# A change to a kernel

A Trainium2 kernel in raw Bass. Each change is traced through the code before it is run; then its result is given, and at the end why.

## The inputs

From the reference program:

~~~python
D_MODEL = 1024
BATCH = 1
SEQ = 256
DEPTH = 1
N_META = 16
EPS = 1e-6
BLOCK = 128
D_RNN = D_MODEL
RG_BLOCKS = 8
RG_BS = D_RNN // RG_BLOCKS
CONV_W = 4
RG_C = 8.0
MLA_HEADS = 16
Q_LORA = 384
KV_LORA = 256
QK_NOPE = 64
QK_ROPE = 32
V_DIM = 64
ROPE_BASE = 10000.0
PEER_HEADS = 8
PEER_NKEYS = 128
PEER_EXPERTS = PEER_NKEYS * PEER_NKEYS
PEER_QDIM = 256
PEER_TOPK = 16
IN_SIZES = (D_RNN, D_RNN, Q_LORA, KV_LORA, QK_ROPE, D_MODEL, D_MODEL)
IN_SPLITS = tuple(int(s) for s in np.cumsum(IN_SIZES)[:-1])
D_IN = int(sum(IN_SIZES))
DEPTH_2 = 2
N_A_LAYERS = DEPTH_2 // 2
N_B_LAYERS = DEPTH_2 - N_A_LAYERS
D_FF = ((8 * D_MODEL // 3) + 127) // 128 * 128
CONV_WIDTH = 31
HEAD_DIM = 128
N_HEADS = D_MODEL // HEAD_DIM
MOBA_BLOCK = 256
MOBA_TOPK = 3
Q_CHUNK = 32
RMS_EPS = 1e-6
LN_EPS = 1e-5
MACARON_WEIGHT = 0.5
NEG_INF = -1e30
_drawn_inputs = setup_inputs
def setup_inputs(seed=0):
    out = dict(first_inputs(seed))
    for name, value in second_inputs(seed + 1).items():
        if name != "x":
            out[name + "_2"] = value
    return out
def setup_inputs(seed=0):
    import zlib
    import numpy as np
    out = dict(_drawn_inputs(seed))
    spreads = {}
    factors = {'norm1_g': 3.36,
     'rg_ba': 8.0,
     'rg_bx': 6.246,
     'q_norm_g': 6.457,
     'kv_norm_g': 6.664,
     'final_g': 4.05,
     'ffn_norm_post_2': 3.606,
     'mix_norm_pre_2': 3.025,
     'mix_norm_post_2': 2.845,
     'conv_ln_b_2': 2.671,
     'kv_norm_2': 4.657,
     'norm2_g': 5.156,
     'conv_b_in_2': 4.89,
     'conv_b_dw_2': 3.556}
    for name, (base, spread) in spreads.items():
        noise = np.random.default_rng([zlib.crc32(name.encode()), seed]).standard_normal(out[name].shape)
        drawn = base * np.exp(spread * noise) if base else spread * noise
        out[name] = __import__('jax').numpy.asarray(drawn.astype(out[name].dtype))
    for name, factor in factors.items():
        out[name] = (out[name] * factor).astype(out[name].dtype)
    return out
~~~

## The kernel

This version passes the check below. Parts that the changes do not touch are left out, as marked.

~~~python
from contextlib import ExitStack
import numpy as np
import concourse.bass as bass
from concourse import mybir
ACT = mybir.ActivationFunctionType
ALU = mybir.AluOpType
AX = mybir.AxisListType
BF16 = mybir.dt.bfloat16
F32 = mybir.dt.float32
F32R = mybir.dt.float32r
I32 = mybir.dt.int32
U32 = mybir.dt.uint32
D = 1024
NC = D // 128
NMETA = 16
NX = 256
T = NMETA + NX
# ... lines 18 to 21 left out
PH, PK, NKEY = 8, 16, 128
CW, DWW = 4, 31
SLAB = 8
NRAW, NSPLIT = 3, 4
# ... lines 26 to 48 left out
class Queue:
    def __init__(self, engine, sem):
        self.e, self.sem, self.n, self.seen = engine, sem, 0, {}
    def __call__(self, ins):
        ins.then_inc(self.sem, 1)
# ... lines 54 to 57 left out
    def wait(self, *tokens):
        for sem, value in tokens:
            if value > self.seen.get(id(sem), 0):
                self.seen[id(sem)] = value
                self.e.wait_ge(sem, value)
class Program:
    def __init__(self, nc, stream):
# ... lines 65 to 68 left out
        self.V = Queue(nc.vector, sem("s_dve"))
        self.A = Queue(nc.scalar, sem("s_act"))
        self.P = Queue(nc.tensor, sem("s_pe"))
        self.G = Queue(nc.gpsimd, sem("s_pool"))
        self.S = Queue(nc.sync, sem("s_sp"))
        self.order = []
        self.PS = self.ctx.enter_context(nc.psum_tensor("PS", [128, 8, 512], F32))
        self.free = [[] for _ in range(8)]
        self.cnt = 0
    def sb(self, name, shape, dt=F32, ctx=None, side="left"):
        return (ctx or self.ctx).enter_context(self.nc.sbuf_tensor(name, shape, dt, side=side))
# ... lines 80 to 89 left out
    def bank(self, b):
        assert self.free[b] is not None, b
        self.P.wait(*self.free[b])
        self.free[b] = None
        return self.PS[:, b, :]
# ... lines 95 to 113 left out
    def split_lo(self, s):
        hi, lo = self.whi[s % NSPLIT], self.wlo[s % NSPLIT]
# ... lines 116 to 158 left out
    def mm(self, out, l, r, start, stop):
        return self.nc.tensor.matmul(out, l, r, start=start, stop=stop, skip_group_check=True)
    def mm3(self, out, l, r, start=True, stop=True):
        self.mm(out, l[0], r[0], start, False)
        self.mm(out, l[0], r[1], False, False)
        return self.mm(out, l[1], r[0], False, stop)
    def wmm(self, out, name, k, c, x, start, stop, want=False):
        w = self.tile(name, k, c)
        ins = self.mm3(out, w, x, start, stop)
# ... lines 168 to 171 left out
    def wmm_row(self, outs, name, k, cols, x, after_hi, after_lo, start, stop):
# ... lines 173 to 182 left out
        for out, (w, end) in zip(outs, tiles):
            ins = self.mm(out, w[0], x[1], False, stop)
# ... lines 185 to 189 left out
    def act(self, out, in_, func, after=(), **kw):
        self.A.wait(*after)
        return self.A(self.nc.scalar.activation(out, in_, func, **kw))
    def tt(self, out, a, b, op, after=()):
        self.V.wait(*after)
        return self.V(self.nc.vector.tensor_tensor(out, a, b, op))
# ... lines 196 to 200 left out
    def stt(self, out, a, s, b, op0, op1, after=()):
        self.V.wait(*after)
        return self.V(self.nc.vector.scalar_tensor_tensor(out, a, s, b, op0, op1))
    def lo(self, lo, src, hi, after=()):
        return self.tt(lo, src, hi.bitcast(F32), ALU.subtract, after)
    def colsum(self, b, blocks, n):
        return ColSum(self, b, blocks, n)
    def pool_sum(self, c, x, after):
# ... lines 209 to 211 left out
        G = self.G
        if c == 1:
            x0, t0 = self.acc_first
            G.wait(self.acc_read, *t0, *after)
        else:
            x0 = self.acc
            G.wait(self.acc_tok, *after)
        self.acc_tok = G(self.nc.gpsimd.tensor_tensor(self.acc, x0, x, ALU.add))
    def spread(self, b, col, blocks, after):
        ps = self.bank(b)
        self.P.wait(*after)
        for i, (c0, n) in enumerate(blocks):
            ins = self.mm(ps[:, c0:c0 + n], col[0:n, i:i + 1].broadcast_to([n, 128]), self.ident[0:n, 0:n], i == 0, True)
# ... lines 225 to 230 left out
        self.free[sums.b] = [t]
# ... lines 232 to 241 left out
        self.free[cs.b] = [ta]
# ... lines 243 to 246 left out
    def scale_split(self, xs, gs, rb, tmps, his, los, after=()):
        toks, late = [], None
        for x, g, tmp, hi, lo in zip(xs, gs, tmps, his, los):
            t = self.stt(tmp, x, g, rb, ALU.mult, ALU.mult, after=after)
            th = self.act(hi, tmp, ACT.Copy, after=[t, *after])
            if late:
                toks.append(self.lo(*late))
            late = (lo, tmp, hi, [th])
        toks.append(self.lo(*late))
        return toks
class AllSum:
    def __init__(self, pr, b, n, width):
        self.pr, self.b, self.n, self.i, self.width = pr, b, n, 0, width
        self.ps = pr.bank(b)[:, 0:width]
    def add(self, x, after):
        self.pr.P.wait(*after)
        self.ins = self.pr.mm(self.ps, self.pr.ones, x, self.i == 0, self.i == self.n - 1)
        self.i += 1
    def done(self):
        assert self.i == self.n
        return self.pr.P(self.ins)
class ColSum:
    def __init__(self, pr, b, blocks, n):
        self.pr, self.b, self.blocks, self.n, self.i = pr, b, blocks, n, 0
        self.ps = pr.bank(b)
    def add(self, x, after):
        pr = self.pr
        pr.P.wait(*after)
        for j, (c0, n) in enumerate(self.blocks):
            self.ins = pr.mm(self.ps[0:n, j:j + 1], x[:, c0:c0 + n], pr.ones[:, 0:1],
                             self.i == 0 and j == 0, self.i == self.n - 1)
        self.i += 1
    def done(self):
        assert self.i == self.n
        return self.pr.P(self.ins)
    def spans(self):
        out = []
        for j, (c0, n) in enumerate(self.blocks):
# ... lines 285 to 291 left out
def build(nc, stream, params, consts, xt, mt, keys, out, stop=None):
    pr = Program(nc, stream)
    V, A, P, G, S = pr.V, pr.A, pr.P, pr.G, pr.S
    sb, act, tt, ts, stt, lo = pr.sb, pr.act, pr.tt, pr.ts, pr.stt, pr.lo
# ... lines 296 to 300 left out
    pr.ones, pr.ident = ones[:, :], con[:, :]
    pr.std = sb("std", [128, 8])[:, :]
    pr.rcol = sb("rcol", [128, 8])[:, :]
    pr.junk = sb("junk", [128, 1])[:, :]
    pr.acc = sb("acc", [128, NX])[:, :]
# ... lines 306 to 309 left out
    X = [H[:, c, NMETA:T] for c in range(NC)]
    col = lambda name, c: par[:, PCOL[name] + c:PCOL[name] + c + 1]
    pr.spread_tok = pr.acc_read = P.last()
    t_x = [pr.load(H[:, 2 * i:2 * i + 2, NMETA:T], xt[:, 2 * i:2 * i + 2, :]) for i in range(4)]
    t_m = pr.load(H[:, :, 0:NMETA], mt, A)
    t_par = pr.load(par[:, :], params, A)
    t_con = pr.load(con[:, :], consts["ident"], A)
# ... lines 317 to 323 left out
    def finish():
        V.wait(*[q.last() for q in (V, A, P, G)])
        t = V(vec.memset(pr.std[:, 0:1], 0.0))
        S.wait(t)
        t = pr.load(out, H[:, :, NMETA:T])
# ... lines 329 to 339 left out
def block1(pr, env):
    nc, V, A, P, G, S = pr.nc, pr.V, pr.A, pr.P, pr.G, pr.S
    act, tt, ts, stt, lo = pr.act, pr.tt, pr.ts, pr.stt, pr.lo
# ... lines 343 to 345 left out
    sb = lambda name, shape, dt=F32: pr.sb(name, shape, dt, ctx)
    nh, nl = sb("nh", [128, NC, T], F32R), sb("nl", [128, NC, T], F32R)
    R = sb("R", [128, NC, T])
    XR = sb("XR", [128, NC, CW - 1 + T])
    XC = sb("XC", [128, NC, T])
    kvh, kvl = sb("kvh", [128, 2, T], F32R), sb("kvl", [128, 2, T], F32R)
    qnh, qnl = sb("qnh", [128, 3, NX], F32R), sb("qnl", [128, 3, NX], F32R)
    Kh, Kl = sb("Kh", [128, 4, T], F32R), sb("Kl", [128, 4, T], F32R)
    qs = sb("qs", [128, 2, NX])
# ... lines 355 to 361 stand in the diff
    flat = gate[0][:, :, :].rearrange("p c t -> p (c t)")
    ckv = flat[:, 0:2 * T].rearrange("p (c t) -> p c t", c=2)
    cq = flat[:, 2 * T:2 * T + 3 * NX].rearrange("p (c t) -> p c t", c=3)
    kr = gate[1][0:32, :, :].rearrange("p c t -> p (c t)")[:, 0:3 * T].rearrange("p (c t) -> p c t", c=3)
    krh, krl = Vh[0:32, 2, 0:T], Vl[0:32, 2, 0:T]
    at_xc = [0, T, D, D + T, 0, T, D - T, 2 * D - T]
    xch, xcl = ([v[:, :, :].rearrange("p c t -> p (c t)")[:, o:o + T] for o in at_xc] for v in (Vh, Vl))
    small = sb("small", [128, 64])
# ... lines 370 to 380 left out
    for c in range(NC):
        if c % 2:
            t = tt(R[:, c, :], H[:, c, :], H[:, c, :], ALU.mult, after=[env["t_x"][c // 2]])
        else:
            t = act(R[:, c, :], H[:, c, :], ACT.Square, after=[env["t_x"][c // 2]])
        cs.add(R[:, c, :], [t])
# ... lines 387 to 391 left out
    ntok = pr.scale_split([H[:, c, :] for c in range(NC)], [col("g1", c) for c in range(NC)], rb,
                          [R[:, c, :] for c in range(NC)], [nh[:, c, :] for c in range(NC)],
                          [nl[:, c, :] for c in range(NC)], after=[rt])
    n1 = [(nh[:, c, :], nl[:, c, :]) for c in range(NC)]
    n1x = [(nh[:, c, NMETA:T], nl[:, c, NMETA:T]) for c in range(NC)]
    lam = env["par"][:, PCOL["lam"]:PCOL["lam"] + NC]
    def on_pool(out, a, b, op0, op1=None, s2=None):
        G.wait(G.last())
# ... lines 400 to 405 stand in the diff
    on_pool(ls[:, 1, :], lam, 0.0, ALU.max)
    t = on_pool(ls[:, 1, :], ls[:, 0, :], ls[:, 1, :], ALU.subtract)
    t = act(ls[:, 2, :], ls[:, 1, :], ACT.Exp, after=[t])
    pr.ready_for(ACT.Sqrt)
    G.wait(t)
    t = on_pool(ls[:, 3, :], ls[:, 2, :], 2.0, ALU.add)
    V.wait(t)
    t = V(vec.reciprocal(ls[:, 4, :], ls[:, 3, :]))
    G.wait(t)
    on_pool(ls[:, 5, :], ls[:, 2, :], ls[:, 4, :], ALU.mult)
    on_pool(ls[:, 6, :], ls[:, 5, :], ls[:, 5, :], ALU.mult)
    on_pool(ls[:, 7, :], ls[:, 6, :], 1.0 / 19, ALU.mult, ALU.add, 1.0 / 17)
    for n in (15, 13, 11, 9, 7, 5, 3, 1):
        on_pool(ls[:, 7, :], ls[:, 7, :], ls[:, 6, :], ALU.mult)
        on_pool(ls[:, 7, :], ls[:, 7, :], 1.0 / n, ALU.add)
    on_pool(ls[:, 7, :], ls[:, 7, :], ls[:, 5, :], ALU.mult)
    on_pool(ls[:, 7, :], ls[:, 7, :], -2.0, ALU.mult)
    on_pool(ls[:, 8, :], ls[:, 7, :], ls[:, 0, :], ALU.add)
# ... lines 424 to 426 left out
    banks = [pr.bank(b) for _, _, b in first]
# ... lines 428 to 433 left out
    def project_xr(m):
        b = (2, 0, 6)[m % 3]
        ps = pr.bank(b)[:, 0:T]
        for k in range(NC):
            t = pr.wmm(ps, "xr", k, m, n1[k], k == 0, k == NC - 1, want=k == NC - 1)
        t_x = act(XR[:, m, CW - 1:], ps, ACT.Copy, after=[t])
        t = act(XC[:, m, :], ps, ACT.Identity, after=[t], scale=col("cw", (CW - 1) * NC + m), bias=col("cb", m))
        pr.free[b] = [t]
# ... lines 442 to 448 left out
    t = tt(kr[:, 0, :], banks[2][0:32, 0:T], ktab[0:32, :], ALU.mult, after=[done[2]])
    t = tt(kr[:, 1, :], banks[2][32:64, 0:T], ktab[32:64, :], ALU.mult)
    pr.free[2] = [t]
    t_krs = tt(kr[:, 2, :], kr[:, 0, :], kr[:, 1, :], ALU.add, after=[t])
    for m in range(2):
        V.wait(sqt[m])
        pr.free[m] = [V(vec.tensor_copy(ckv[:, m, :], banks[m][:, 0:T]))]
# ... lines 456 to 461 left out
    for m in range(2):
        kvs.add(R[:, m, :], [sqt[m]])
    for m in range(3):
        qsum.add(R[:, 2 + m, 0:NX], [sqt[2 + m]])
# ... lines 466 to 471 left out
    def latents():
# ... lines 473 to 479 left out
        high = lambda js, toks: [act(job[4], job[3], ACT.Copy, after=[t]) for job, t in zip(js, toks)]
        def low(js, toks):
            for (x, g, rb, r, hi, low, to, rt), t in zip(js, toks):
                to.append(lo(low, r, hi, [t]))
        tk = scale(jobs[:2])
        pr.free[4] = [tk[-1]]
        yield
        tq = scale(jobs[2:])
        pr.free[5] = [tq[-1]]
        th, tkr = high(jobs[:2], tk), act(krh, kr[:, 2, :], ACT.Copy, after=[t_krs])
# ... lines 490 to 492 left out
        th = high(jobs[2:], tq)
        t_kr.append(lo(krl, kr[:, 2, :], krh, [tkr]))
# ... lines 495 to 497 left out
    rope_jobs = [(q, dst, src) for dst, src in ((Kh, krh), (Kl, krl)) for q in (64, 96)]
    rope = {}
    def place_rope():
        if rope_jobs:
            q, dst, src = rope_jobs.pop(0)
            G.wait(t_kr[0 if src is krh else 1], G.last())
            rope["t"] = G(nc.gpsimd.tensor_copy(dst[q:q + 32, :, :], src.bitcast(F32).unsqueeze(1).broadcast_to([32, 4, T])))
# ... lines 505 to 510 left out
    def gates(m):
# ... lines 512 to 514 left out
        ps = pr.bank(br)[:, 0:T]
        tr = pr.wmm(ps, "rg_wa", m, 0, xc, True, True, want=True)
        t = act(R[:, m, :], ps, ACT.Sigmoid, after=[tr, qtok[-1], kvtok[-1]], bias=col("ba", m))
        pr.free[br] = [t]
        ps = pr.bank(bi)[:, 0:T]
        ti = pr.wmm(ps, "rg_wx", m, 0, xc, True, True, want=True)
        gtok["pe", m] = ti
        wait = [ti] + ([gtok["ix", m - 2]] if m >= 2 else [])
        ti = act(isig[:, m % 2, :], ps, ACT.Sigmoid, after=wait, bias=col("bx", m))
        pr.free[bi] = [ti]
        G.wait(ti, gtok["x", m], G.last())
        gtok["ix", m] = G(nc.gpsimd.tensor_tensor(XC[:, m, :], XC[:, m, :], isig[:, m % 2, :], ALU.mult))
        gtok["r", m] = t
    def split_xc(m):
        wait = [gtok["c", m]] + ([gtok["pe", m - 4]] if m in (4, 5) else [])
        th = act(xch[m], XC[:, m, :], ACT.Copy, after=wait)
        gtok["x", m] = lo(xcl[m], XC[:, m, :], xch[m], [th, *wait])
    ktok, qtk, s_done = {}, {}, {}
    def project_k(h):
        b = 3 if h else 7
        ps = pr.bank(b)[:, 0:T]
# ... lines 536 to 538 left out
        for j in range(2):
            s = (h + j) % 4
            wait = [t] + ([s_done[h + j - 4]] if h + j >= 4 else [])
            th = act(Kh[0:64, s, :], ps[64 * j:64 * j + 64, :], ACT.Copy, after=wait)
            ktok[h + j] = lo(Kl[0:64, s, :], ps[64 * j:64 * j + 64, :], Kh[0:64, s, :], [th, *wait])
        pr.free[b] = [ktok[h + 1]]
    def project_q(h):
        b = 2 if h > 1 else 7
        ps = pr.bank(b)[:, 0:NX]
# ... lines 548 to 550 left out
        wait = [s_done[h - 2]] if h >= 2 else []
        t = tt(qs[:, h % 2, :], ps, qtab[:, :], ALU.mult, after=[t, t_qt, *([qtk[h - 2]] if h >= 2 else [])])
        pr.free[b] = [t]
        qtk["s"] = t, wait
    def split_q(h):
        t, wait = qtk["s"]
        th = act(qh[:, h % 2, :], qs[:, h % 2, :], ACT.Copy, after=[t, *wait])
        qtk[h] = lo(ql[:, h % 2, :], qs[:, h % 2, :], qh[:, h % 2, :], [th, *wait])
    for m in range(NC):
# ... lines 560 to 568 left out
        for k in range(CW - 1):
            t = stt(XC[:, m, :], XR[:, m, k:k + T], col("cw", k * NC + m), XC[:, m, :], ALU.mult, ALU.add,
# ... lines 571 to 583 left out
    vt = {}
    vbank = {(0, 0): 0, (1, 0): 1, (2, 0): 3, (0, 1): 7, (1, 1): 2, (2, 1): 6}
    def project_v(g):
        for k in range(2):
            w = pr.tile("ukv_v", k, 4 * g, 4)
            for i, (c0, n) in enumerate(TB):
                if k == 0:
                    vt["ps", i, g] = pr.bank(vbank[i, g])
                x = kvn[k]
                ins = pr.mm3(vt["ps", i, g][0:n, :], (x[0][:, c0:c0 + n], x[1][:, c0:c0 + n]), w, k == 0, k == 1)
            t = pr.tile_end(ins) or P(ins)
        vt["pe", g] = t
    def split_v(g):
        for i in ((1, 0, 2) if g else (0, 1, 2)):
            n = TB[i][1]
            ps = vt["ps", i, g][0:n, :]
            c = slice(512 * g, 512 * g + 512)
            th = act(Vh[0:n, i, c], ps, ACT.Copy, after=[vt["pe", g], gtok["pe", NC - 1 if g else NC - 3], rope["t"]])
            vt["v"] = lo(Vl[0:n, i, c], ps, Vh[0:n, i, c], [th])
            pr.free[vbank[i, g]] = [vt["v"]]
    fill = {"m": 0, "k": 0}
    names = ["gr", "g_rnn", "g_att"]
    def filler(n):
        for _ in range(n):
# ... lines 608 to 611 left out
            if k == 0:
                fill["ps"] = pr.bank(b)[:, 0:NX]
            t = pr.wmm(fill["ps"], names[m // NC], k, m % NC, n1x[k], k == 0, k == NC - 1, want=k == NC - 1)
            fill["k"] = k + 1
            if k == NC - 1:
                t = act(gate[m // NC][:, m % NC, :], fill["ps"], ACT.Copy, after=[t])
                pr.free[b] = [t]
                fill["m"], fill["k"], fill["tok", m // NC] = m + 1, 0, t
    seg, seen = [NX, T], [NMETA + 128, T]
    ptok = {}
    def scores(h):
        P.wait(qtk[h], ktok[h], rope["t"])
        for i in range(2):
            n = seg[i]
            ps = pr.bank(4 + i)[:, 0:n]
            c = slice(128 * i, 128 * i + 128)
            ins = pr.mm3(ps, (qh[:, h % 2, c], ql[:, h % 2, c]), (Kh[:, h % 4, 0:n], Kl[:, h % 4, 0:n]))
            s_done[h, i] = P(ins)
        s_done[h] = s_done[h, 1]
    def softmax(h):
        out = []
        wait = [ptok["T", h - 2]] if h >= 2 else []
        for i in range(2):
            n, s = seen[i], Sm[:, h % 2, i, 0:seen[i]]
            mn, sm, rc = (small[:, 8 * (2 * (h % 2) + i) + j:8 * (2 * (h % 2) + i) + j + 1] for j in range(3))
            V.wait(s_done[h, i], t_mk, *wait)
            t = V(vec.tensor_tensor_reduce(s, pr.PS[:, 4 + i, 0:n], mask[:, i, 0:n], 1.0, 3e38, ALU.add, ALU.min, mn))
# ... lines 639 to 642 left out
        for te, s, sm, rc, n, i in out:
            V.wait(te)
            t = V(vec.reciprocal(rc, sm))
            ptok["p", h, i] = ts(s, s, rc, None, ALU.mult, after=[t])
        yield
    def transposes(h):
        P.wait(ptok["p", h, 0], ptok["p", h, 1], t_sm0)
        b6, b3 = pr.bank(6), pr.bank(3)
        for c in range(2):
            for i in range(2):
                nc.tensor.transpose(b6[:, 256 * c + 128 * i:256 * c + 128 * i + 128],
                                    Sm[:, h % 2, i, 128 * c:128 * c + 128], pr.ident)
# ... lines 655 to 674 stand in the diff
        th = act(oh[r, h // 2, :], ps[r, 0:256], ACT.Copy, after=[t])
        ptok["o", h] = lo(ol[r, h // 2, :], ps[r, 0:256], oh[r, h // 2, :], [th])
        pr.free[7] = [ptok["o", h]]
    def rnn(h):
        A.wait(t_ls)
        if h < NC:
            m = h
            tt_ = act(XR[:, m, 0:T], R[:, m, :], ACT.Tanh, after=[gtok["r", m], gtok["c", m]], scale=ls[:, 9, m:m + 1])
            ta = act(R[:, m, :], R[:, m, :], ACT.Exp, after=[tt_], scale=ls[:, 8, m:m + 1])
            gtok["a", m] = ta
        if 0 < h <= NC:
            m = h - 1
            t = tt(isig[:, m % 2, :], R[:, m, :], R[:, m, :], ALU.mult, after=[gtok["a", m], gtok["ix", NC - 1]])
            gtok["s"] = stt(XR[:, m, 0:T], isig[:, m % 2, :], 1.0, XR[:, m, 0:T], ALU.add, ALU.mult, after=[t])
        if h == NC:
            gtok["q"] = act(XR[:, :, 0:T], XR[:, :, 0:T], ACT.Sqrt, after=[gtok["s"]])
        for m in ([h - NC - 1] if NC < h < HEADS1 else []) + ([NC - 1] if h == HEADS1 - 1 else []):
            t = tt(XC[:, m, :], XC[:, m, :], XR[:, m, 0:T], ALU.mult, after=[gtok["q"]])
            V.wait(t)
            gtok["h"] = V(vec.tensor_tensor_scan(XR[:, m, 0:T], R[:, m, :], XC[:, m, :], 0.0, ALU.mult, ALU.add))
# ... lines 695 to 745 left out
    for m in range(NC):
        b = m % 6
        ps = pr.bank(b)[:, 0:NX]
        for k in range(NC):
            P.wait(ptok["o", 2 * k], ptok["o", 2 * k + 1])
            t = pr.wmm(ps, "w_attn_out", k, m, (oh[:, k, :], ol[:, k, :]), k == 0, k == NC - 1, want=k == NC - 1)
        t = tt(gate[2][:, m, :], ps, gate[2][:, m, :], ALU.mult, after=[t, gtk[2, m // 2]])
        pr.free[b] = [t]
        t = tt(gate[0][:, m, :], gate[0][:, m, :], XR[:, m, NMETA:T], ALU.mult, after=[gtk[0, m // 2], gtok["h"]])
        th = act(nh[:, m, 0:NX], gate[0][:, m, :], ACT.Copy, after=[t, last_n1])
        if m:
            hrt.append(lo(*late))
        late = (nl[:, m, 0:NX], gate[0][:, m, :], nh[:, m, 0:NX], [th])
    hrt.append(lo(*late))
    att_read = P.last()
    mtok = []
    for m in range(NC):
        b = (m + 2) % 6
        ps = pr.bank(b)[:, 0:NX]
# ... lines 765 to 767 left out
        t = tt(gate[1][:, m, :], ps, gate[1][:, m, :], ALU.mult, after=[t, gtk[1, m // 2]])
        pr.free[b] = [t]
        t = tt(gate[1][:, m, :], gate[1][:, m, :], gate[2][:, m, :], ALU.add, after=[t])
        th = act(oh[:, m, :], gate[1][:, m, :], ACT.Copy, after=[t, att_read])
        mtok.append(lo(ol[:, m, :], gate[1][:, m, :], oh[:, m, :], [th]))
    xt = []
    for m in range(NC):
        b = (m + 4) % 6
        ps = pr.bank(b)[:, 0:NX]
# ... lines 777 to 779 left out
        xt.append(tt(X[m], X[m], ps, ALU.add, after=[t]))
        pr.free[b] = [xt[-1]]
    pr.xtok = xt
    ctx.close()
    pr.fence()
def norm_x(pr, X, xtok, sq, gs, eps, dst, rb, after=()):
    cs = pr.allsum(6, NC)
    for c in range(NC):
        t = pr.act(sq[:, c, :], X[c], ACT.Square, after=[xtok[c], *after])
        cs.add(sq[:, c, :], [t])
# ... lines 790 to 795 left out
def peer(pr, env):
    nc, V, A, P, G, S = pr.nc, pr.V, pr.A, pr.P, pr.G, pr.S
    act, tt, ts, stt, lo = pr.act, pr.tt, pr.ts, pr.stt, pr.lo
    X, col, consts, eps6, keys = env["X"], env["col"], env["consts"], env["eps6"], env["keys"]
    vec = nc.vector
    NU = 2 * PH
    right = ExitStack()
    left = ExitStack()
    cact = pr.sb("act", [128, NKEY * NX], F32, right, side="right")
# ... lines 805 to 807 left out
    SCR = NKEY // 2
# ... lines 809 to 813 left out
    sc = scr(2 * NU * NKEY).rearrange("p (a u n) -> p a u n", a=2, u=NU)
    t12 = scr(2 * NU * PK).rearrange("p (a u n) -> p a u n", a=2, u=NU)
    i12 = scr(2 * NU * PK, U32).rearrange("p (a u n) -> p a u n", a=2, u=NU)
    f12 = scr(2 * NU * PK).rearrange("p (a u n) -> p a u n", a=2, u=NU)
# ... lines 818 to 820 left out
    top = scr(NU * PK).rearrange("p (u n) -> p u n", u=NU)
    sel = scr(NU * PK, U32).rearrange("p (u n) -> p u n", u=NU)
    sab = [scr(NU * PK, U32).rearrange("p (u n) -> p u n", u=NU) for _ in range(2)]
    fab = [scr(NU * PK).rearrange("p (u n) -> p u n", u=NU) for _ in range(2)]
    hot = scr(4 * PK * PK).rearrange("p (u j a) -> p u j a", u=4, j=PK)
    iab = [scr(NU * PK).rearrange("p (u n) -> p u n", u=NU) for _ in range(2)]
    gs = scr(NU * PK).rearrange("p (u n) -> p u n", u=NU)
    gsum = scr(NU)
    io128 = scr(NKEY)
    io16 = io128[:, 0:PK]
    kraw = scr(2 * NKEY).rearrange("p (a n) -> p a n", a=2)
    sqs = cact[:, 0:NC * NX].rearrange("p (c t) -> p c t", c=NC)
    assert at[0] <= NKEY * NX
    n2tok = norm_x(pr, X, pr.xtok, sqs, [[col("g2", c) for c in range(NC)]], eps6, [(nh, nl, sqs)],
# ... lines 835 to 848 stand in the diff
    def stage1(a, m):
        us = [m, PH + m]
        t = {}
        for u in us:
            V.wait(tok["sc", a, m])
            t[u] = V(vec.max(t12[:, a, u, 0:8], sc[:, a, u, :]))
        for u in us:
            V.wait(t[u])
            V(vec.max_index(i12[:, a, u, 0:8], t12[:, a, u, 0:8], sc[:, a, u, :]))
        yield
        for j, u in enumerate(us):
            V.wait(tok.get(("rep", j), t[u]))
            t[u] = V(vec.match_replace(rep[j], t12[:, a, u, 0:8], sc[:, a, u, :], -3.0e38))
        for j, u in enumerate(us):
            V.wait(t[u])
            t[u] = V(vec.max(t12[:, a, u, 8:16], rep[j]))
        for j, u in enumerate(us):
# ... lines 866 to 868 left out
    def stage2():
        t_f = V(vec.tensor_copy(f12[:, :, :, :], i12[:, :, :, :]))
        yield
        for u0 in range(0, NU, 2):
            us = [u0, u0 + 1]
            t = {}
            for j, u in enumerate(us):
                c4 = cand[j].rearrange("p (a b) -> p a b", a=PK)
                t[j] = tt(c4, t12[:, 0, u, :].unsqueeze(2).broadcast_to([128, PK, PK]),
                          t12[:, 1, u, :].unsqueeze(1).broadcast_to([128, PK, PK]), ALU.add, after=[V.last()])
            for j, u in enumerate(us):
# ... lines 880 to 882 left out
            for j, u in enumerate(us):
                V.wait(t[j])
                V(vec.max_index(sel[:, u, 0:8], top[:, u, 0:8], cand[j]))
            for j, u in enumerate(us):
                t[j] = V(vec.match_replace(cand2[j], top[:, u, 0:8], cand[j], -3.0e38))
            yield
            for j, u in enumerate(us):
                V.wait(t[j])
                t[j] = V(vec.max(top[:, u, 8:16], cand2[j]))
            for j, u in enumerate(us):
# ... lines 893 to 895 left out
        t = tt(gs[:, :, :], top[:, :, :], top[:, :, 0:1].broadcast_to([128, NU, PK]), ALU.subtract, after=[V.last()])
# ... lines 897 to 904 left out
        t1 = V(vec.tensor_reduce(gsum, gs[:, :, :], AX.X, ALU.add))
        V.wait(t1)
        t1 = V(vec.reciprocal(gsum, gsum))
        tok["gs"] = tt(gs[:, :, :], gs[:, :, :], gsum.unsqueeze(2).broadcast_to([128, NU, PK]), ALU.mult, after=[t1])
# ... lines 909 to 911 left out
        for a in range(2):
            for u in range(0, NU, 4):
                t = tt(hot[:, :, :, :], fab[a][:, u:u + 4, :].unsqueeze(3).broadcast_to(sh),
                       io16.unsqueeze(1).unsqueeze(1).broadcast_to(sh), ALU.is_equal, after=[V.last()])
                yield
                t = tt(hot[:, :, :, :], hot[:, :, :, :], f12[:, a, u:u + 4, :].unsqueeze(2).broadcast_to(sh), ALU.mult,
# ... lines 918 to 920 left out
                tok["i"] = V(vec.tensor_reduce(iab[a][:, u:u + 4, :], hot[:, :, :, :], AX.X, ALU.add))
                yield
    def background():
        for a, m in order_a:
            yield from stage1(a, m)
        V.wait(V.last())
        yield from stage2()
    order_a = [(a, m) for m in range(PH) for a in range(2)]
    bg = background()
    qt = {}
# ... lines 931 to 944 stand in the diff
    for gi, grp in enumerate(groups):
        bs = [(i + j) % 5 for j in range(len(grp))]
        pss = [pr.bank(b)[:, 0:NX] for b in bs]
        done = []
        for k in range(NC):
            P.wait(n2tok[k])
            for (a, m), ps in zip(grp, pss):
                t = pr.wmm(ps, "wq", k, 2 * m + a, n2[k], k == 0, k == NC - 1, want=k == NC - 1)
                if k == NC - 1:
                    done.append(t)
        for (a, m), ps, t, b in zip(grp, pss, done, bs):
            wait = [t] + ([qt["s", i - 2]] if i >= 2 else [])
            th = act(q2h[:, i % 2, :], ps, ACT.Copy, after=wait)
            qt[i] = lo(q2l[:, i % 2, :], ps, q2h[:, i % 2, :], [th, *wait])
# ... lines 959 to 967 left out
    wq.close()
    HK = NKEY // 2
    TG = 8
    iT = [pr.sb(f"iT{a}", [128, NX], BF16, left) for a in range(2)]
    gp = [pr.sb(f"gp{a}", [128, NX], BF16, left) for a in range(3)]
    iorep = pr.sb("iorep", [128, NKEY * TG], BF16, left)
# ... lines 974 to 977 left out
    def gather_routes():
        t = V(vec.tensor_copy(io3, io128.unsqueeze(2).broadcast_to([128, NKEY, TG])))
        P.wait(tok["i"], tok["gs"])
        for a, src in enumerate((iab[0], iab[1], gs)):
            ps = pr.bank(4 + a)
            for blk in range(2):
                t = P(nc.tensor.transpose(ps[:, 128 * blk:128 * blk + 128],
                                          src[:, PH * blk:PH * blk + PH, :].rearrange("p u n -> p (u n)"), pr.ident))
            if a < 2:
                t = act(iT[a][:, :], ps[:, 0:NX], ACT.Copy, after=[t])
                pr.free[4 + a] = [t]
            else:
# ... lines 990 to 992 left out
                t = tt(r[:, 0:NX], ps[:, 0:NX], gp[0][:, :], ALU.subtract, after=[t])
# ... lines 994 to 996 left out
                t = tt(r[:, NX:2 * NX], r[:, 0:NX], gp[1][:, :], ALU.subtract, after=[t])
# ... lines 998 to 1003 left out
    def coefs(half, ohA, ohB):
        i0 = half * HK
        ctk = {}
        def onehots(g):
# ... lines 1008 to 1013 left out
            tt(ohA[s], bc(iT[1], NKEY), io3, ALU.is_equal)
            t = tt(oh1, bc(iT[0], HK), io3[:, i0:i0 + HK, :], ALU.is_equal, after=[V.last()])
            V.wait(t)
            for p in range(3):
                t = tt(ohB[s][p], oh1, bc(gp[p], HK), ALU.mult)
            ctk["oh", g] = t
        def multiply(g):
            v = cview[:, TG * g:TG * g + TG, i0:i0 + HK]
            ps = pr.PS[:, 4 + g % 4, :].rearrange("p (t i) -> p t i", t=TG)
            tok["coef"] = tt(v, ps, v, ALU.mult, after=[ctk["pe", g], tok["act"]])
            pr.free[4 + g % 4] = [tok["coef"]]
        onehots(0)
        for g in range(NG):
# ... lines 1027 to 1030 left out
            ps = pr.bank(4 + g % 4)
            P.wait(ctk["oh", g])
            for x in range(TG):
                for p in range(3):
                    ins = pr.mm(ps[:, HK * x:HK * x + HK], ohA[s][:, :, x], ohB[s][p][:, :, x], p == 0 and x == 0, p == 2)
            ctk["pe", g] = P(ins)
# ... lines 1037 to 1040 left out
    TAIL = NKEY - 16
    assert at[0] <= TAIL * NX
    bf = cact[:, TAIL * NX:].bitcast(BF16)
    part = lambda o, n: bf[:, o * TG:(o + n) * TG].rearrange("p (i t) -> p i t", t=TG)
    cgen = None
    for e in range(NKEY):
        if e == HK:
# ... lines 1048 to 1052 left out
            cgen = coefs(0, [part(s * NKEY, NKEY) for s in range(2)],
                         [[part(2 * NKEY + (3 * s + p) * HK, HK) for p in range(3)] for s in range(2)])
# ... lines 1055 to 1060 left out
        ps = pr.bank(b)[:, 0:NX]
# ... lines 1062 to 1064 left out
        pr.free[b] = [t]
# ... lines 1066 to 1081 left out
    vt, ct = {}, {}
    def split_coef(e):
        if e >= NKEY:
            return
        wait = [vt[e - NCF]] if e >= NCF else []
        th = act(ch[:, e % NCF, :], chunk(e), ACT.Copy, after=wait)
        ct[e] = lo(cl[:, e % NCF, :], chunk(e), ch[:, e % NCF, :], [th, *wait])
# ... lines 1089 to 1103 left out
        vt[e] = t
# ... lines 1105 to 1109 left out
    pr.xtok = []
# ... lines 1111 to 1118 left out
class PreNorm:
    def __init__(self, pr, X, sq, sets, eps):
        self.pr, self.X, self.sq, self.sets, self.eps = pr, X, sq, sets, eps
# ... lines 1122 to 1125 left out
        pr, X = self.pr, self.X
        for i, (g, hi, lo) in enumerate(self.sets[:1]):
# ... lines 1128 to 1131 left out
    def split(self, i, c, xt):
        pr, X = self.pr, self.X
        g, hi, lo = self.sets[i]
        th = pr.act(hi[:, c, :], X[c], ACT.Copy, after=[xt], scale=g[c])
# ... lines 1136 to 1138 left out
        pr, last = self.pr, NC - 1
# ... lines 1140 to 1148 left out
        pr.acc_read = pr.P.last()
        return t
def block2(pr, env, stop):
    nc, V, A, P, G, S = pr.nc, pr.V, pr.A, pr.P, pr.G, pr.S
    act, tt, ts, stt, lo = pr.act, pr.tt, pr.ts, pr.stt, pr.lo
# ... lines 1154 to 1166 left out
    def groups(p, name, ms, x, bank0, nb, on_done, first=4, tick=lambda: None, func=None, col=False):
        ms = list(ms)
        bank = lambda i: bank0 + i % nb
# ... lines 1170 to 1186 left out
        before = [P.last(), V.last()]
# ... lines 1188 to 1215 left out
        pr.ahead(los=1)
        rb = rp
        rt = pr.rstd(cs, D, eps6, rb)
        pr.acc_read = rt
        pr.ahead(his=1)
        pr.xtok = []
# ... lines 1222 to 1235 left out
        pr.ahead(los=2)
        rt = pr.rstd(cs, D, eps6, rp)
        pr.ahead(his=1)
# ... lines 1239 to 1245 left out
    def ffn(i, p, follow):
# ... lines 1247 to 1254 left out
        def on_done(m, ps, b, t, rt):
            j, up = m % NFF, m >= NFF
            s = j % 3
            if not up:
                wait = [ended["g", j - 3], ended["h", j - 3]] if j >= 3 else []
                t = tt(gsc[:, s, :], ps, rbs, ALU.mult, after=[t, rt, *wait])
# ... lines 1261 to 1264 left out
            t = tt(hf[:, s, :], ps, rbs, ALU.mult, after=[t, rt, *wait])
# ... lines 1266 to 1280 left out
    def conv(p, follow):
# ... lines 1282 to 1298 left out
        G.wait(t_w)
# ... lines 1300 to 1302 left out
        def diagonals(i):
# ... lines 1304 to 1307 left out
            th = act(dgh[:, s, :], pr.ident, ACT.Copy, after=wait, scale=whf[:, j:j + 1])
            G.wait(*wait)
# ... lines 1310 to 1336 left out
        def on_done(m, ps, b, t, rt):
            c, g = m % NC, m >= NC
            s = c % 2
            if g:
                wait = [st["g", c - 2]] if c >= 2 else []
                t = tt(ga[:, s, 0, :], ps, rbs, ALU.mult, after=[t, rt, *wait])
# ... lines 1343 to 1346 left out
            t = tt(ga[:, s, 1, :], ps, rbs, ALU.mult, after=[t, rt])
            pr.free[b] = [t]
            st["u", c] = stt(u[:, c, DWW - 1:], ga[:, s, 1, :], col("bin", m), sg[:, s, :], ALU.add, ALU.mult,
# ... lines 1350 to 1352 left out
            else:
                i = c - first_pe
                th = act(uh[:, i, :], u[:, c, :], ACT.Copy, after=[st["u", c], t_pad])
                st["s", i] = lo(ul[:, i, :], u[:, c, :], uh[:, i, :], [th])
# ... lines 1357 to 1359 left out
        def centre(c, src, after):
            if src is None:
                t = tt(w[:, c, :], w[:, c, :], m0, ALU.subtract, after=after)
            else:
                t = stt(w[:, c, :], src, col("bdw", c), m0, ALU.add, ALU.subtract, after=after)
# ... lines 1365 to 1367 left out
        def add_sums(c):
            sums[0].add(w[:, c, :], [d[c]])
            sums[1].add(sq[:, c, :], [st["q", c]])
        m0, sums, early = rbs, None, []
        for i in range(NPE):
            c = first_pe + i
            ps = pr.bank(i)[:, 0:NX]
            P.wait(st["s", i])
            for k in range(DWW):
# ... lines 1377 to 1382 left out
                dgused[j] = P(pr.mm3(ps, (dgh[:, s, :], dgl[:, s, :]), (uh[:, i, k:k + NX], ul[:, i, k:k + NX]), k == 0,
# ... lines 1384 to 1386 left out
                if k == 6 and i == 2:
                    cs = pr.allsum(4, 2)
                    for e in range(first_pe, c):
                        cs.add(w[:, e, :], [wt[e]])
                    t = act(m0, cs.ps, ACT.Copy, after=[cs.done(), t_rbs], scale=1.0 / 256)
# ... lines 1392 to 1415 left out
        pr.ahead(los=2)
# ... lines 1417 to 1426 left out
        pr.free[7] = [t]
        t = act(var, var, ACT.Sqrt, after=[t], bias=eps5)
        pr.ready_for(ACT.Silu)
        minus = lambda c: stt(w[:, c, :], sums[0].ps, -1.0 / D, w[:, c, :], ALU.mult, ALU.add)
# ... lines 1431 to 1434 left out
        pr.free[6] = [less[-1]]
        hi, ctok, late = [], [], None
        for c in range(NC):
            t = tt(w[:, c, :], w[:, c, :], var, ALU.mult, after=[less[c], rt])
            t2 = act(sq[:, c, :], w[:, c, :], ACT.Silu, after=[t], scale=col("lng", c), bias=col("lnb", c))
            hi.append(act(nh[:, c, :], sq[:, c, :], ACT.Copy, after=[t2]))
            if late:
                ctok.append(lo(*late))
            late = (nl[:, c, :], sq[:, c, :], nh[:, c, :], [hi[c]])
        ctok.append(lo(*late))
# ... lines 1445 to 1449 left out
    def attention(p, follow):
        ac = ExitStack()
        kvh, kvl = kv["h"], kv["l"]
        Kh = pr.sb("aKh", [128, NC, NX], F32R, ac)
        Kl = pr.sb("aKl", [128, NC, NX], F32R, ac)
        Vh = pr.sb("aVh", [128, 2, D], F32R, ac)
        Vl = pr.sb("aVl", [128, 2, D], F32R, ac)
        ks = pr.sb("aks", [128, 4, NX], F32, ac)
        qs = pr.sb("aqs", [128, 2, NX], F32, ac)
        qh = pr.sb("aqh", [128, 2, NX], F32R, ac)
# ... lines 1460 to 1470 stand in the diff
        def k_done(m, ps, b, t, rt):
            wait = [ktok[m - 4]] if m >= 4 else []
            t = tt(ks[:, m % 4, :], ps, rbs, ALU.mult, after=[t, rt, *wait])
            pr.free[b] = [t]
            th = act(Kh[:, m, :], ks[:, m % 4, :], ACT.Copy, after=[t])
            k_lo()
            st["late"] = m, th
        def k_lo():
            if st["late"]:
                m, th = st["late"]
                ktok[m] = lo(Kl[:, m, :], ks[:, m % 4, :], Kh[:, m, :], [th])
# ... lines 1482 to 1487 left out
        ps = {ig: pr.bank(2 + j) for j, ig in enumerate(vb)}
        for k in range(NC):
            for g in range(2):
                w = pr.tile("wv", k, 4 * g, 4)
                for i, (c0, nn) in enumerate(XB):
                    ins = pr.mm3(ps[i, g], (kvn[k][0][:, c0:c0 + nn], kvn[k][1][:, c0:c0 + nn]), w, k == 0,
                                 k == NC - 1)
                t = pr.tile_end(ins) or P(ins)
            p.split(1, k, pr.xtok[k])
        for j, (i, g) in enumerate(vb):
            c = slice(512 * g, 512 * g + 512)
            th = act(Vh[:, i, c], ps[i, g], ACT.Copy, after=[t], scale=rc[:, i:i + 1])
            t_v = stt(Vl[:, i, c], ps[i, g], rc[:, i:i + 1], Vh[:, i, c].bitcast(F32), ALU.mult, ALU.subtract, after=[th])
            pr.free[2 + j] = [t_v]
        qt, s_done, tk = {}, {}, {}
        oh, ol = kvh, kvl
        kv_read = t
        def project_q(h, part):
            if h >= HEADS2:
                return
            if part == 0:
                qt["ps"] = pr.bank(h % 2)[:, 0:NX]
            ps = qt["ps"]
            for k in range(4 * part, 4 * part + 4):
                P.wait(p.toks[1][k])
                t = pr.wmm(ps, "wq2", k, h, n[k], k == 0, k == NC - 1, want=k == NC - 1)
            if part == 0:
# ... lines 1515 to 1519 left out
        def split_q(h):
            if h >= HEADS2:
                return
            t = qt["s"]
            wait = [s_done[h - 2]] if h >= 2 else []
            th = act(qh[:, h % 2, :], qs[:, h % 2, :], ACT.Copy, after=[t, *wait])
            qt[h] = lo(ql[:, h % 2, :], qs[:, h % 2, :], qh[:, h % 2, :], [th, *wait])
        seg = [(0, 128), (128, 256)]
        def scores(h):
# ... lines 1529 to 1536 stand in the diff
            out = []
            for i, (c0, nn) in enumerate(seg):
                s = Sm[:, h % 2, c0:c0 + nn]
                j0 = 8 * (2 * (h % 2) + i)
                mn, sm, rs = (small[:, j0 + j:j0 + j + 1] for j in range(3))
                V.wait(s_done[h, i], t_b, *([tk["T", h - 2]] if h >= 2 else []))
                t = V(vec.tensor_tensor_reduce(s, pr.PS[:, 2 + i, 0:nn], bias[:, h, c0:c0 + nn], 1.0, 3e38, ALU.add,
                                               ALU.min, mn))
                pr.free[2 + i] = [t]
                out.append((act(s, s, ACT.Exp, after=[t], bias=mn, scale=-1.0, accum_out=sm), s, sm, rs, i))
            yield
            for te, s, sm, rs, i in out:
                V.wait(te)
                t = V(vec.reciprocal(rs, sm))
                tk["p", h, i] = ts(s, s, rs, None, ALU.mult, after=[t])
            yield
        def transposes(h):
            P.wait(tk["p", h, 0], tk["p", h, 1])
            ps = pr.bank(4)
            for j in range(3):
                c = slice(128 * j, 128 * j + 128)
                ins = nc.tensor.transpose(ps[:, c], Sm[:, h % 2, c], pr.ident)
# ... lines 1559 to 1574 stand in the diff
            pr.free[5] = [tk["o", h]]
        rows = {"k": 0}
        def wo_row():
            k = rows["k"]
            if k == 0:
                rows["ps"] = [pr.bank(b)[:, 0:NX] for b in WO_BANKS]
            rows["k"] = k + 1
            rows["t"] = pr.wmm_row(rows["ps"], "wo", k, range(4), (oh[:, k, :], ol[:, k, :]), tk["oh", k], tk["o", k],
                                   k == 0, k == NC - 1)
# ... lines 1584 to 1588 left out
        for h in range(HEADS2):
# ... lines 1590 to 1592 left out
            for part in range(2):
                project_q(h + 2, part) if h + 2 < HEADS2 else wo_row()
# ... lines 1595 to 1607 left out
        ends = post_norm(gains("mpost1"), [(oh[:, k, :], ol[:, k, :]) for k in range(NC)],
                         {k: tk["o", k] for k in range(NC)}, "wo", NC, follow,
                         begun=list(zip(WO_BANKS, rows["ps"], rows["t"])))
        ac.close()
# ... lines 1612 to 1629 left out
    if stop == "b3":
# ... lines 1631 to 1635 left out
def matrices(a):
# ... lines 1637 to 1644 left out
    m = {
# ... lines 1646 to 1650 left out
        "wq": a["peer_wq"][0], "uT": a["peer_u"][0].T, "v": a["peer_v"][0],
# ... lines 1652 to 1658 left out
def lay_stream(order, a):
    m = matrices(a)
    out = np.zeros((NSLAB, 128, SLAB, 128), np.float32)
    for i, (name, k, c) in enumerate(order):
# ... lines 1663 to 1681 left out
def constants():
# ... lines 1683 to 1688 left out
    qtab = -scale * np.concatenate([np.ones((NOPE, T), f), cos, sin])[:, NMETA:]
    q = np.arange(NX).reshape(2, 128).T[:, :, None] + NMETA
# ... lines 1691 to 1695 left out
    return {
        "ident": np.eye(128, dtype=f), "qtab": qtab.astype(f), "ktab": np.concatenate([cos, sin]).astype(f),
# ... lines 1698 to 1722 left out
~~~

## The check

Each version is built for the chip and then run in the instruction-level simulator with its race detector on. The run must end, and the outputs must be finite and agree with the reference within bounds. A version can fail by a data race, a semaphore race, a deadlock, NaN or inf, wrong values, a read of memory that it has not written, or a refusal by the build. The simulator fills memory that was never written with NaN and refuses most reads of bytes that still belong to an earlier tile.

## Change 1, to the kernel above

~~~diff
--- before.py
+++ after.py
@@ -355,7 +355,7 @@
     qh, ql = sb("qh", [128, 2, NX], F32R), sb("ql", [128, 2, NX], F32R)
     Vh, Vl = sb("Vh", [128, 3, D], F32R), sb("Vl", [128, 3, D], F32R)
     Sm = sb("Sm", [128, 2, 2, T])
-    PTh, PTl = sb("PTh", [128, 640], F32R), sb("PTl", [128, 640], F32R)
+    PTh, PTl = sb("PTh", [128, 768], F32R), sb("PTl", [128, 768], F32R)
     oh, ol = sb("oh", [128, NC, NX], F32R), sb("ol", [128, NC, NX], F32R)
     gate = [sb(f"gate{i}", [128, NC, NX]) for i in range(3)]
     isig = sb("isig", [128, 2, T])
@@ -400,6 +400,8 @@
         if isinstance(b, float):
             return G(nc.gpsimd.tensor_scalar(out, a, b, s2, op0, op1) if op1 else nc.gpsimd.tensor_scalar(out, a, b, None, op0))
         return G(nc.gpsimd.tensor_tensor(out, a, b, op0))
+    for v in (PTh, PTl):
+        G(nc.gpsimd.memset(v[0:NMETA, 512:640].bitcast(F32), 0.0))
     t_sm0 = G(nc.gpsimd.memset(Sm[:, :, 0, NMETA + 128:NX], 0.0))
     G.wait(env["t_par"])
     on_pool(ls[:, 0, :], lam, 0.0, ALU.min)
@@ -655,20 +657,18 @@
         t = P(nc.tensor.transpose(b3[0:16, 256:384], Sm[:, h % 2, 1, 256:272], pr.ident))
         ptok["T", h] = t
         wait = [t] + ([ptok["O", h - 1]] if h else [])
-        b = act(PTh[0:16, 512:640], b3[0:16, 256:384], ACT.Copy, after=wait)
+        b = act(PTh[0:16, 640:768], b3[0:16, 256:384], ACT.Copy, after=wait)
         a = act(PTh[:, 0:512], b6, ACT.Copy)
-        pr.free[3] = [lo(PTl[0:16, 512:640], b3[0:16, 256:384], PTh[0:16, 512:640], [b, *wait])]
+        pr.free[3] = [lo(PTl[0:16, 640:768], b3[0:16, 256:384], PTh[0:16, 640:768], [b, *wait])]
         ptok["PT", h] = lo(PTl[:, 0:512], b6, PTh[:, 0:512], [a])
         pr.free[6] = [ptok["PT", h]]
     def outputs(h):
         ps = pr.bank(7)
-        P.wait(ptok["PT", h], vt["v"])
+        P.wait(ptok["PT", h], vt["v"], t_sm0)
         c = slice(128 * (h // 2), 128 * (h // 2) + 128)
-        for j in range(2):
-            pr.mm3(ps[:, 0:256], (Vh[:, j, c], Vl[:, j, c]),
-                   (PTh[:, 256 * j:256 * j + 256], PTl[:, 256 * j:256 * j + 256]), j == 0, False)
-        ins = pr.mm3(ps[:, 128:256], (Vh[0:16, 2, c], Vl[0:16, 2, c]), (PTh[0:16, 512:640], PTl[0:16, 512:640]),
-                     False, True)
+        for j, n in enumerate((128, 128, 16)):
+            k = slice(256 * j, 256 * j + 256)
+            ins = pr.mm3(ps[:, 0:256], (Vh[0:n, j, c], Vl[0:n, j, c]), (PTh[0:n, k], PTl[0:n, k]), j == 0, j == 2)
         t = P(ins)
         ptok["O", h] = t
         r = slice(64 * (h % 2), 64 * (h % 2) + 64)
@@ -835,14 +835,13 @@
                    cact[:, NC * NX:NC * NX + NX])[0]
     n2 = [(nh[:, c, :], nl[:, c, :]) for c in range(NC)]
     wq = ExitStack()
-    kh = pr.sb("kh", [128, 2, NKEY], F32R, wq)
-    kl = pr.sb("kl", [128, 2, NKEY], F32R, wq)
+    kk = pr.sb("kk", [128, 2, 2, NKEY], F32R, wq)
     q2h = pr.sb("q2h", [128, 2, NX], F32R, wq)
     q2l = pr.sb("q2l", [128, 2, NX], F32R, wq)
     t = pr.load(kraw, keys, A)
     V.wait(t)
-    t = act(kh[:, :, :], kraw, ACT.Copy, after=[t])
-    t_key = lo(kl[:, :, :], kraw, kh[:, :, :], [t])
+    t = act(kk[:, :, 0, :], kraw, ACT.Copy, after=[t])
+    t_key = lo(kk[:, :, 1, :], kraw, kk[:, :, 0, :], [t])
     io = pr.load(io128, consts["iota"], A)
     tok = {}
     jobs = []
@@ -931,14 +930,20 @@
     P.wait(t_key)
     groups = [order_a[0:5]] + [[x] for x in order_a[5:]]
     def key_scores(i, a, m, bank):
-        ps = pr.bank(bank)[:, 0:256]
+        ps = pr.bank(bank)
         P.wait(qt[i])
         for blk in range(2):
             c = slice(128 * blk, 128 * blk + 128)
-            ins = pr.mm3(ps[:, c], (q2h[:, i % 2, c], q2l[:, i % 2, c]), (kh[:, a, :], kl[:, a, :]))
+            o = slice(256 * blk, 256 * blk + 256)
+            both = kk[:, a, :, :].rearrange("p s n -> p (s n)")
+            pr.mm(ps[:, o], q2h[:, i % 2, c], both, True, False)
+            ins = pr.mm(ps[:, o], q2l[:, i % 2, c], both, False, True)
         t = P(ins)
         qt["s", i] = t
-        t = act(sc[:, a, m:NU:PH, :], ps.rearrange("p (b n) -> p b n", b=2), ACT.Copy, after=[t])
+        part = ps.rearrange("p (b s n) -> p b s n", b=2, s=2)
+        s = sc[:, a, m:NU:PH, :]
+        t = act(s, part[:, :, 0, :], ACT.Copy, after=[t])
+        t = tt(s, part[:, :, 1, :], s, ALU.add, after=[t])
         pr.free[bank] = [t]
         tok["sc", a, m] = t
     i = 0
@@ -1460,11 +1465,13 @@
         ql = pr.sb("aql", [128, 2, NX], F32R, ac)
         bias = pr.sb("abias", [128, HEADS2, 384], F32, ac)
         Sm = pr.sb("aSm", [128, 2, 384], F32, ac)
-        PTh = pr.sb("aPTh", [128, 2, 384], F32R, ac)
-        PTl = pr.sb("aPTl", [128, 2, 384], F32R, ac)
+        PTh = pr.sb("aPTh", [128, 2, 512], F32R, ac)
+        PTl = pr.sb("aPTl", [128, 2, 512], F32R, ac)
         small = pr.sb("asmall", [128, 64], F32, ac)
         rc = pr.sb("arc", [128, 2], F32, ac)
         t_b = pr.load(bias[:, :, :], consts["alibi"], A)
+        for v in (PTh, PTl):
+            t_0 = G(nc.gpsimd.memset(v[:, :, 256:384].bitcast(F32), 0.0))
         kvn = [(kvh[:, c, :], kvl[:, c, :]) for c in range(NC)]
         ktok = {}
         st = {"late": None}
@@ -1529,8 +1536,7 @@
             P.wait(qt[h], ktok[h])
             for i, (c0, nn) in enumerate(seg):
                 c = slice(128 * i, 128 * i + 128)
-                ins = pr.mm3(pr.bank(2 + i)[:, 0:nn], (qh[:, h % 2, c], ql[:, h % 2, c]),
-                             (Kh[:, h, 0:nn], Kl[:, h, 0:nn]))
+                ins = pr.mm3(pr.bank(2 + i)[:, 0:NX], (qh[:, h % 2, c], ql[:, h % 2, c]), (Kh[:, h, :], Kl[:, h, :]))
                 s_done[h, i] = P(ins)
             s_done[h] = s_done[h, 1]
         def softmax(h):
@@ -1559,16 +1565,18 @@
             t = P(ins)
             tk["T", h] = t
             wait = [t] + ([tk["O", h - 2]] if h >= 2 else [])
-            th = act(PTh[:, h % 2, :], ps[:, 0:384], ACT.Copy, after=wait)
-            tk["PT", h] = lo(PTl[:, h % 2, :], ps[:, 0:384], PTh[:, h % 2, :], [th, *wait])
+            for (a, b), (c, e) in (((0, 256), (0, 256)), ((384, 512), (256, 384))):
+                th = act(PTh[:, h % 2, a:b], ps[:, c:e], ACT.Copy, after=wait)
+                tk["PT", h] = lo(PTl[:, h % 2, a:b], ps[:, c:e], PTh[:, h % 2, a:b], [th, *wait])
             pr.free[4] = [tk["PT", h]]
         def outputs(h):
             ps = pr.bank(5)
-            P.wait(tk["PT", h], t_v)
+            P.wait(tk["PT", h], t_v, t_0)
             c = slice(128 * h, 128 * h + 128)
-            pt = lambda a, b: (PTh[:, h % 2, a:b], PTl[:, h % 2, a:b])
-            pr.mm3(ps[:, 0:256], (Vh[:, 0, c], Vl[:, 0, c]), pt(0, 256), True, False)
-            t = P(pr.mm3(ps[:, 128:256], (Vh[:, 1, c], Vl[:, 1, c]), pt(256, 384), False, True))
+            for j in range(2):
+                k = slice(256 * j, 256 * j + 256)
+                ins = pr.mm3(ps[:, 0:256], (Vh[:, j, c], Vl[:, j, c]), (PTh[:, h % 2, k], PTl[:, h % 2, k]), j == 0, j == 1)
+            t = P(ins)
             tk["O", h] = t
             th = tk["oh", h] = act(oh[:, h, :], ps[:, 0:256], ACT.Copy, after=[t, kv_read])
             tk["o", h] = lo(ol[:, h, :], ps[:, 0:256], oh[:, h, :], [th, kv_read])
~~~

### Trace

1. The hunks, in the diff's order.
- block1 allocations: PTh/PTl go from 640 to 768 columns.
- block1 Pool: two memsets zero rows 0:16, columns 512:640, of PTh and PTl, ahead of `t_sm0`.
- block1 transposes/outputs: the 16-row part moves to 640:768, P also waits on `t_sm0`, and there are three mm3 calls into bank 7 columns 0:256.
- peer allocations: kh and kl become one `kk` [128,2,2,128].
- key_scores: a whole bank, four matmuls of 256 columns, an ACT copy, then a DVE add into sc.
- attention allocations: aPTh/aPTl go from 384 to 512 per slot, with Pool memsets of 256:384 and token `t_0`.
- attention scores: 256 columns in bank 2 and in bank 3.
- attention transposes: the bank 4 evacuation is split into two act/lo pairs.
- attention outputs: two mm3 calls into bank 5 columns 0:256, and a wait on `t_0`.

2. block1 layout. `for j, n in enumerate((128, 128, 16))` gives k = 0:256, 256:512 and 512:768. For j=2, rows 0:16 are read. Columns 512:640 come from the memsets, and 640:768 from `act(PTh[0:16, 640:768], ...)` and the matching lo. Queries 0..127 see only keys 0..143 (`seen` = NMETA+128), so zero is the right weight for keys 256..271. Every byte read has a writer, in both PTh and PTl.

3. Does `t_sm0` cover the two memsets before it? They are G calls, each adding 1 to s_pool, and `t_sm0` is the next G call. The Trainium skill's GPSIMD page says that each Q7 core starts N+1 only after its share of N, and that an instruction completes when all eight cores are done. The count at `t_sm0` therefore includes both memsets. No Pool instruction reads their bytes, so that page's warning about one core reading another's partitions does not apply. `P.wait(ptok["PT", h], vt["v"], t_sm0)` closes it.

4. Bank 7 flags: start on j=0's first matmul, stop on j=2's last, and all nine matmuls cover columns 0:256. The first sets the bits and the rest add. For j=2 the stationary operand is Vh[0:16, 2, c], the rows split_v writes with n=16. In block1 transposes the DVE lo on bank 3 waits on `b`, while the next ACT instruction reads bank 6. Those are different banks. The lo on bank 6 waits on `a`. No overlap within a bank arises there.

5. Is the memset through `.bitcast(F32)` into an F32R tile legal? The width is 4 bytes, memory is SBUF, and Pool may write SBUF. Zero has the same bits in either form. Whether the builder demands an F32R-typed producer for an F32R operand is something the Trainium skill does not say; the printed lines show no refusal, so this stays a small residual risk.

6. peer keys. `act(kk[:, :, 0, :], kraw, ...)` has [128,2,128] on both sides, and lo writes `kk[:, :, 1, :]` after it. `both` for one a is 256 contiguous columns, kh then kl. P waits on `t_key` beforehand. All of kk is written before its first read.

7. key_scores, blk=0: q2h with start=True into 0:256, then q2l adds. blk=1: start=True into 256:512 clears the whole bank's bits, including those of 0:256. Does that harm blk 0? Its last matmul was issued before it, and the PSUM page says that only bits are cleared, not data. Nothing further accumulates into 0:256. Closed.

8. The sum: part 0 is (q2h+q2l)·kh and part 1 is (q2h+q2l)·kl, so the total is q·k with the additional small low-low term. `part[:, :, 0, :]` takes columns 0:128 and 256:384, for u=m and u=PH+m, matching `m:NU:PH`. The DVE add has one PSUM input and one SBUF input, within the limit of one PSUM tensor. It waits on the ACT copy, so the two engines do not read the bank together. `pr.free[bank] = [t]` and `tok["sc", a, m]` carry the add's token, which implies the copy. For first, middle and last i, its dependencies (P, then ACT) are earlier program items, so no cycle arises.

9. Attention layout. seg is (0,128),(128,256), so Sm holds q0..127×k0..127 in 0:128 and q128..255×k0..255 in 128:384. The transposes place keys 0..127 for both query halves in ps 0:256, and keys 128..255 for queries 128.. in 256:384. The destinations 0:256 and 384:512, with 256:384 zero, match k = 0:256 and 256:512. `t_0` is the second memset's token and covers both tiles. Earlier tenants of that space and the fences between stages are left out, so nothing is concluded about them.

10. Attention scores: `Kh[:, h, :]` is 256 wide and wholly written by k_done/k_lo for head h. Softmax reads 0:nn. Bank 2 receives unused extra columns only. Values are unaffected.

11. The attention evacuation, by hand for h=0. `wait = [t]`.
- ACT A0: `act(PTh[:, 0, 0:256], ps[:, 0:256], after=wait)`.
- DVE L0: `lo(PTl[:, 0, 0:256], ps[:, 0:256], ...)` after [A0, t].
- ACT A1: `act(PTh[:, 0, 384:512], ps[:, 256:384], after=wait)`.
- DVE L1: after [A1, t].

Is A1 ordered against L0? A1's waits are t, and O[h-2] for h>=2. Neither involves L0. A1 follows A0 on the ACT queue, and L0 is released by A0's completion, so both become ready at the same moment. Both read bank 4 over all 128 partitions, L0 columns 0:256 and A1 columns 256:384.

12. Do two reads of disjoint columns matter? The Trainium skill's PSUM page says that a ScalarE read with a VectorE read in one bank and quadrant raises PSUM_COLLISION, disjoint columns included, and can return wrong data. The removed version had one act and then one lo behind it, so its bank 4 readers were serialised. Elsewhere `V.wait(sqt[m])` precedes a DVE copy from a bank, which fits the same care. project_k does overlap ACT and DVE on one bank, but on partitions 64:128 against 0:64, which are different quadrants. That exemption does not reach step 11, where all four quadrants coincide. The overlap recurs for a middle head such as h=4 (waits t, O[2]) and for the last, h=7.

13. The rest of the evacuation: `tk["PT", h]` is L1's token. L0 precedes it on the in-order DVE queue, and L1 waits on A1, so P sees all four writes. `pr.free[4]` is L1, so the next transposes are ordered after every reader. Outputs in bank 5: act, then lo waiting on it. Closed.

14. Weighing. Layouts, zero blocks, accumulation flags and the key sum all hold. The one fault is A1 against L0 on bank 4: unordered, on two engines, same bank and quadrants, and made ready together by A0's completion in every head. It would be met at the first attention head as a PSUM bank conflict. The forecast is a race report, ahead of the lesser doubt about the F32 memset into an F32R tile.

Verdict before the run: it fails with a data race (chance of passing: 12 in 100).

### Result

The version failed with a data race.

~~~text
PsumBankConflict: PSUM bank conflict (core 0): DVE READ(PS) and the earlier Activation READ(PS) both use PSUM bank 4, partitions 0-31, and nothing orders them: the earlier instruction is Activation instruction #1673 and engine DVE is only synchronized with Activation instructions through #1672.
Prior Instruction I-28175 : ACT Activation out=[dt.float32r@aPTh_set+384:[[1024, 128], [1, 128]]] in=[dt.float32@PS_set+2304:[[4096, 128], [1, 128]], 0, 1, 0] func=ActivationFunctionType.Copy  update:S[s_act]++1
Current Instruction I-28174 : DVE TensorTensor wait:S[s_pe]>=995 out=[dt.float32r@aPTl_set:[[1024, 128], [1, 256]]] in=[dt.float32@PS_set+2048:[[4096, 128], [1, 256]], dt.float32@aPTh_set:[[1024, 128], [1, 256]]] op=AluOpType.subtract  update:S[s_dve]++1
~~~

## Trying a fix

Steps 11 and 12 found it: DVE I-28174 is L0 (PTl from PS, 256 columns), Activation I-28175, #1673, is A1 (128 columns at `PTh+384`), and #1672 is A0. The repair must put both ACT reads of bank 4 before either DVE read.

~~~diff
--- before.py
+++ after.py
@@ -1566,6 +1566,8 @@
             tk["T", h] = t
             wait = [t] + ([tk["O", h - 2]] if h >= 2 else [])
-            for (a, b), (c, e) in (((0, 256), (0, 256)), ((384, 512), (256, 384))):
+            spans = (((0, 256), (0, 256)), ((384, 512), (256, 384)))
+            for (a, b), (c, e) in spans:
                 th = act(PTh[:, h % 2, a:b], ps[:, c:e], ACT.Copy, after=wait)
+            for (a, b), (c, e) in spans:
                 tk["PT", h] = lo(PTl[:, h % 2, a:b], ps[:, c:e], PTh[:, h % 2, a:b], [th, *wait])
             pr.free[4] = [tk["PT", h]]
~~~

After the first loop `th` is A1's token, and A0 precedes it on the same queue, so both `lo` calls start after both ACT reads. `pr.free[4]` still holds the last `lo`, so the next head's transposes stay behind every reader. No count or space changes and no wait cycle appears. What remains is a fault hidden later in the run, such as an unseen tenant of the memset columns or a numerical bound. Chance of passing: 88 in 100.

The patched version passed the check.

The run confirms, in the build and the simulator though not on a chip, that issuing both copies before both subtractions cures the bank 4 conflict. It keeps the zero block and the 256-column matmuls, and gives up the overlap of the first subtraction with the second copy. "The repair must put both ACT reads of bank 4 before either DVE read" is too strong: making the second `act` wait on the first `lo` would also order them.

## Why change 1 failed

The deciding rule is in the Trainium skill's PSUM page and in the checker's message: two engines on one bank and the same 32 partitions must be ordered, reads included and disjoint columns included. Before the change, a single `act` followed by a `lo` that waited on it kept these lines apart. By that page overlapping reads raise PSUM_COLLISION and mostly return wrong data, so a chip would be harmed where the two overlap in time. That is likely here.

The trace in hindsight. The forecast was right. Step 11 decided it and step 12 supplied the rule.

Step 11 is false where it says "both become ready at the same moment". A1's printed wait is only `wait`, already met when A0 could start, while L0 needs A0's completion. The ScalarE page says that back-to-back ACTIVATEs overlap by about 93 ns, so A1 may start before L0 is released. Step 14 repeats the error with "made ready together by A0's completion". The conflict stands.

Step 9 left earlier tenants unjudged, and step 5 left the F32 memset into F32R tiles open. The patched version keeps those memsets and passes, which settles both for the build and the simulator only.

To carry over. When one PSUM evacuation by an ACT copy and a dependent DVE subtract is split into several pairs on the same bank, check that each later ACT read is ordered against the earlier DVE read. The same holds for any two accesses, read or write, by two different engines to one bank and a shared group of 32 partitions: disjoint columns do not separate them, while different banks or different groups do.
